# A change to a kernel

A Trainium2 kernel in raw Bass. Each change is traced through the code before it is run; then its result is given, and at the end why.

## The reference

~~~python
import jax, jax.numpy as jnp
from jax import lax
import numpy as np
D_MODEL = 1024
BATCH = 1
SEQ = 1024
DEPTH = 1
DEC_BATCH = 8
DEC_SEQ = 1
PAST_LEN = 4096
PAGE_SIZE = 128
N_HEADS = 8
HEAD_DIM = 64
ATT_DIM = N_HEADS * HEAD_DIM
CONV_DIM = D_MODEL - ATT_DIM
CONV_GROUPS = 8
CONV_WIDTH = 3
Q_BLOCK = 128
EPS = 1e-6
SB_BIAS_INIT = -8.0
PROJ_WIDTHS = (CONV_DIM, CONV_DIM, CONV_DIM, CONV_DIM, ATT_DIM, ATT_DIM, ATT_DIM, ATT_DIM)
PROJ_DIM = 4 * CONV_DIM + 4 * ATT_DIM
kernel_name = "hymba_shortconv_stickbreaking_decode_step"
def _rmsnorm(x, g):
    xf = x.astype(jnp.float32)
    y = xf * lax.rsqrt(jnp.mean(xf * xf, axis=-1, keepdims=True) + EPS)
    return (y * g.astype(jnp.float32)).astype(x.dtype)
def _split_points():
    pts, acc = [], 0
    for w in PROJ_WIDTHS[:-1]:
        acc += w
        pts.append(acc)
    return pts
def _stick_breaking(q, k, v, b_sb, q_pos, k_pos):
    z = jnp.einsum('bqhd,bkhd->bhqk', q, k).astype(jnp.float32) * (HEAD_DIM ** -0.5)
    z = z + b_sb.astype(jnp.float32)[None, :, None, None]
    mask = k_pos[None, :] < q_pos[:, None]
    log_keep = jnp.where(mask, jax.nn.log_sigmoid(-z), 0.0)
    after = lax.cumsum(log_keep, axis=3, reverse=True) - log_keep
    a = jnp.where(mask, jnp.exp(jax.nn.log_sigmoid(z) + after), 0.0)
    return jnp.einsum('bhqk,bkhd->bqhd', a.astype(v.dtype), v)
def _prompt_attend(q, k, v, b_sb):
    B, S, H, Dh = q.shape
    nb = S // Q_BLOCK
    qb = q.reshape(B, nb, Q_BLOCK, H, Dh).transpose(1, 0, 2, 3, 4)
    k_pos = jnp.arange(S, dtype=jnp.int32)
    def block(args):
        q_blk, i = args
        q_pos = i * Q_BLOCK + jnp.arange(Q_BLOCK, dtype=jnp.int32)
        return _stick_breaking(q_blk, k, v, b_sb, q_pos, k_pos)
    o = lax.map(block, (qb, jnp.arange(nb, dtype=jnp.int32)))
    return o.transpose(1, 0, 2, 3, 4).reshape(B, S, H, Dh)
def _sample_attend(q, k, v, b_sb, pool_k, pool_v, page_table):
    Bd, L, H, Dh = q.shape
    past = page_table.shape[1] * pool_k.shape[1]
    past_k = pool_k[page_table].reshape(Bd, past, H, Dh)
    past_v = pool_v[page_table].reshape(Bd, past, H, Dh)
    kk = jnp.concatenate([past_k, k], axis=1)
    vv = jnp.concatenate([past_v, v], axis=1)
    q_pos = past + jnp.arange(L, dtype=jnp.int32)
    k_pos = jnp.arange(past + L, dtype=jnp.int32)
    return _stick_breaking(q, kk, vv, b_sb, q_pos, k_pos)
def _mixer_layer(x, c, conv_prev, attend, w_ada, b_ada, g_pre, w_in, conv_w,
                 g_conv, b_sb, g_attn, w_out, g_post):
    Bsz, L, _ = x.shape
    shift, scale, gate = jnp.split(jax.nn.silu(c) @ w_ada + b_ada, 3, axis=-1)
    h = _rmsnorm(x, g_pre) * (1 + scale[:, None]) + shift[:, None]
    p = h @ w_in
    hc, bc, cc, gc, q, k, v, ga = jnp.split(p, _split_points(), axis=-1)
    u = cc * hc
    u_pad = jnp.concatenate([conv_prev.astype(u.dtype), u], axis=1)
    conv_y = sum(conv_w[i] * u_pad[:, i:i + L] for i in range(CONV_WIDTH))
    new_conv = u_pad[:, L:]
    ya = _rmsnorm(bc * conv_y, g_conv) * jax.nn.silu(gc)
    q = q.reshape(Bsz, L, N_HEADS, HEAD_DIM)
    k = k.reshape(Bsz, L, N_HEADS, HEAD_DIM)
    v = v.reshape(Bsz, L, N_HEADS, HEAD_DIM)
    o = attend(q, k, v, b_sb).reshape(Bsz, L, ATT_DIM)
    yb = _rmsnorm(o, g_attn) * jax.nn.silu(ga)
    m = jnp.concatenate([ya, yb], axis=-1) @ w_out
    y = x + gate[:, None] * _rmsnorm(m, g_post)
    return y, k, v, new_conv
def setup_inputs(seed: int = 0) -> dict:
    key = jax.random.key(seed)
    ks = jax.random.split(key, 20)
    n_pages = PAST_LEN // PAGE_SIZE
    n_used = DEC_BATCH * n_pages
    n_pool = n_used + max(1, n_used // 4)
    f32 = jnp.float32
    D = D_MODEL
    page_table = jax.random.permutation(ks[0], n_pool)[:n_used].reshape(DEC_BATCH, n_pages).astype(jnp.int32)
    return {
        "x_prompt": jax.random.normal(ks[1], (BATCH, SEQ, D), f32),
        "x_sample": jax.random.normal(ks[2], (DEC_BATCH, DEC_SEQ, D), f32),
        "c_prompt": jax.random.normal(ks[3], (BATCH, D), f32),
        "c_sample": jax.random.normal(ks[4], (DEC_BATCH, D), f32),
        "cache_k": jax.random.normal(ks[5], (DEPTH, n_pool, PAGE_SIZE, N_HEADS, HEAD_DIM), f32),
        "cache_v": jax.random.normal(ks[6], (DEPTH, n_pool, PAGE_SIZE, N_HEADS, HEAD_DIM), f32),
        "state_conv": jax.random.normal(ks[7], (DEPTH, DEC_BATCH, CONV_WIDTH - 1, CONV_DIM), f32),
        "page_table": page_table,
        "w_ada": jax.random.normal(ks[8], (DEPTH, D, 3 * D), f32) * (0.5 * D ** -0.5),
        "b_ada": jax.random.normal(ks[9], (DEPTH, 3 * D), f32) * 0.02,
        "g_pre": 1.0 + 0.01 * jax.random.normal(ks[10], (DEPTH, D), f32),
        "w_in": jax.random.normal(ks[11], (DEPTH, D, PROJ_DIM), f32) * D ** -0.5,
        "conv_w": jax.random.normal(ks[12], (DEPTH, CONV_WIDTH, CONV_DIM), f32) * CONV_WIDTH ** -0.5,
        "g_conv": 1.0 + 0.01 * jax.random.normal(ks[13], (DEPTH, CONV_DIM), f32),
        "b_sb": SB_BIAS_INIT + 0.1 * jax.random.normal(ks[17], (DEPTH, N_HEADS), f32),
        "g_attn": 1.0 + 0.01 * jax.random.normal(ks[14], (DEPTH, ATT_DIM), f32),
        "w_out": jax.random.normal(ks[15], (DEPTH, CONV_DIM + ATT_DIM, D), f32) * (CONV_DIM + ATT_DIM) ** -0.5,
        "g_post": 1.0 + 0.01 * jax.random.normal(ks[16], (DEPTH, D), f32),
    }
def reference(x_prompt, x_sample, c_prompt, c_sample, cache_k, cache_v, state_conv,
              page_table, w_ada, b_ada, g_pre, w_in, conv_w, g_conv, b_sb, g_attn, w_out, g_post):
    xp, xs = x_prompt, x_sample
    kp_l, vp_l, cp_l, ks_l, vs_l, cs_l = [], [], [], [], [], []
    for l in range(DEPTH):
        weights = (w_ada[l], b_ada[l], g_pre[l], w_in[l], conv_w[l], g_conv[l],
                   b_sb[l], g_attn[l], w_out[l], g_post[l])
        conv0 = jnp.zeros((xp.shape[0], CONV_WIDTH - 1, CONV_DIM), xp.dtype)
        xp, kp, vp, cp = _mixer_layer(xp, c_prompt, conv0, _prompt_attend, *weights)
        pool_k, pool_v = cache_k[l], cache_v[l]
        attend_s = lambda q, k, v, b, pk=pool_k, pv=pool_v: _sample_attend(q, k, v, b, pk, pv, page_table)
        xs, ksn, vsn, csn = _mixer_layer(xs, c_sample, state_conv[l], attend_s, *weights)
        kp_l.append(kp); vp_l.append(vp); cp_l.append(cp)
        ks_l.append(ksn); vs_l.append(vsn); cs_l.append(csn)
    return (xp, xs, jnp.stack(kp_l), jnp.stack(vp_l), jnp.stack(cp_l),
            jnp.stack(ks_l), jnp.stack(vs_l), jnp.stack(cs_l))
_drawn_inputs = setup_inputs
def setup_inputs(seed=0):
    import zlib
    import numpy as np
    out = dict(_drawn_inputs(seed))
    spreads = {}
    factors = {'g_pre': 4.568, 'g_conv': 8.0, 'b_sb': 7.991, 'g_attn': 8.0, 'g_post': 8.0}
    for name, (base, spread) in spreads.items():
        noise = np.random.default_rng([zlib.crc32(name.encode()), seed]).standard_normal(out[name].shape)
        drawn = base * np.exp(spread * noise) if base else spread * noise
        out[name] = __import__('jax').numpy.asarray(drawn.astype(out[name].dtype))
    for name, factor in factors.items():
        out[name] = (out[name] * factor).astype(out[name].dtype)
    return out
~~~

## The kernel

This version passes the check below. Parts that the changes do not touch are left out, as marked.

~~~python
from contextlib import ExitStack
import concourse.bass as bass
from concourse import mybir
F32 = mybir.dt.float32
BF16 = mybir.dt.bfloat16
F32R = mybir.dt.float32r
I32 = mybir.dt.int32
ALU = mybir.AluOpType
ACT = mybir.ActivationFunctionType
AX_X = mybir.AxisListType.X
P = 128
D = 1024
KT = D // P
SEQ = 1024
TT = SEQ // P
NB = 8
NT = SEQ + NB
NTP = SEQ + 32
CH = NT // 3
HALF = 512
GROUPS = HALF // P
HD = 64
NH = 8
QC = 512
PAGES = 32
NPAIR = PAGES // 2
NQUAD = PAGES // 4
EPS = 1e-6
CLAMP = 40.0
HIDE = -2.0 ** 100
ADA_AT = (8, 16)
OUT_UNITS = 2 * TT
WO_ORDER = [0, 4, 1, 5, 2, 6, 3, 7]
LAST_QUADS = (1, 3, 5, 7, 8, 9)
LAST_PV = 10
SAMPLE_AT = OUT_UNITS - 3
POOL_CONSTS = 9
SLOTS = 32
ACT_SET = "natural_log_exp_and_others"
Q_, K_, V_, GC_, GA_, HC_, CC_, BC_ = range(8)
PART = [4, 5, 6, 3, 7, 0, 2, 1]
PJ = 6
MS = 5
M_KN0, M_KN1, M_KNS, M_CUM0, M_CUM1 = range(MS)
PARTS = [(t, 0, t + 1) for t in range(4)]
for t in range(4, TT):
    PARTS += [(t, t - 3, 4), (t, 0, t - 3)]
UNITS = [(t, b0, nb, h) for t, b0, nb in PARTS for h in range(2)]
NU = len(UNITS)
CARRIED = [u for u, (t, b0, nb, h) in enumerate(UNITS) if t >= 4 and b0 == 0]
CARRIES = [u for u, (t, b0, nb, h) in enumerate(UNITS) if b0 > 0]
R_BA, R_GP, R_CW, R_GC, R_GA, NPAR = 0, 16, 24, 36, 40, 44
LINKS = 8
BATCH = 4
HB = NT // 2
SC = HB // 2
SLABS = ((0, 1), (0, 3), (1, 2))
PIECES = {"open": (((0, 1, range(0, 2)),), ((0, 1, range(2, 4)),), ((0, 5, range(0, 2)),), ((0, 5, range(2, 4)),)),
# ... lines 59 to 62 left out
EARLY = ((), (1, 5), (2, 6), (3, 7, 11), (4, 15), (12, 16), (13, 17))
GATING_AT = {0: 0, 1: 1, 2: 2, 4: 3, 5: 4, 6: 5}
def first_col(u):
    return QC - P * UNITS[u][2]
def pairs_at(slot):
    if slot < 6:
        return (2 * slot, 2 * slot + 1)
    late = [s for s in range(6, SLOTS) if s < 10 or s % 2 or s % 4 == 0]
    return (12 + late.index(slot),) if slot in late else ()
def pieces_at(u):
    i = u // 2
    step, chunk = ("open", "mid")[i] if i < 2 else i % 3, 2 + i // 3
    return [[(chunk + back, j, ks) for back, j, ks in piece] for piece in PIECES[step][2 * (u % 2):2 * (u % 2) + 2]]
def quad_of(slot):
    for parity, slots in ((1, (0, 3, 6, 8, 10, 12, 14, 16)), (0, (20, 22, 24, 26, 28, 30, 32, 33))):
        if slot in slots:
            return parity, slots.index(slot)
    return 0, None
def stick_breaking_mixer(nc, x_prompt, x_sample, c_prompt, c_sample, cache_k, cache_v, state_conv,
# ... lines 82 to 85 left out
    with ctx:
        ctx.enter_context(nc.allow_non_contiguous_dma(reason="per-channel rows of 512 bytes"))
        def sb(name, shape, dt=F32):
            return ctx.enter_context(nc.sbuf_tensor(name, shape, dt))
        def sem(name):
            return ctx.enter_context(nc.semaphore(name))
# ... lines 92 to 121 left out
        zb = sb("zb", [P, NH * PAGES])
        spd = sb("spd", [P, NH * PAGES])
        keep = sb("keep", [P, NH, PAGES])
        apad = sb("apad", [P, BATCH * NH, PAGES])
# ... lines 126 to 136 left out
        ones = sb("ones", [P, 1])
        own = sb("own", [P, NH])
        pick = sb("pick", [P, BATCH])
        par = sb("par", [P, NPAR])
        bsb = sb("bsb", [P, NH])
        rows = sb("rows", [64, D])
        stT = sb("stT", [P, GROUPS, NB, 2])
# ... lines 144 to 147 left out
        kring = ring[:, 0:4096].rearrange("p (s j c) -> p s j c", s=4, j=2)
        vring = ring[:, 4096:8192].rearrange("p (s j c) -> p s j c", s=4, j=2)
        ada_slot = [ring[:, 4096 * i:4096 * (i + 1)].rearrange("p (k c) -> p k c", k=KT) for i in range(2)]
        ada_slot.append(wsl[:, :, :, :].rearrange("p s k c -> p (s k c)").rearrange("p (k c) -> p k c", k=KT))
        def ada_at(n):
            return {0: (0, 1), 1: (1, 1), 2: (2, 1), 3: (1, 2), 4: (0, 2), 5: (1, 3), 7: (1, 4)}[n]
# ... lines 154 to 164 left out
        q_rows = nc.dram_tensor("q_rows", (NB, HALF), F32, kind="Internal").ap()
        gp_row = nc.dram_tensor("gp_row", (1, D), F32, kind="Internal").ap()
        y_parts = nc.dram_tensor("y_parts", (2, GROUPS - 1, P, SEQ), F32, kind="Internal").ap()
        ps = ctx.enter_context(nc.psum_tensor("ps", [P, 8, HALF], F32))
        Z, OB, PJB, DB, MB = 0, 3, 4, 6, 7
        BX, BV, BY = PJB, PJB + 1, MB
        BANK = {1: BX, 2: BX, 5: BV, 3: BV, 6: BY, 7: BY, 4: BY}
# ... lines 172 to 200 left out
        z_full = sem("z_full"); zc_ready = sem("zc_ready"); exp_done = sem("exp_done")
        ln_done = sem("ln_done"); rise_ready = sem("rise_ready")
        scan_done = sem("scan_done"); carry_ready = sem("carry_ready"); lw_ready = sem("lw_ready")
        lwT_full = sem("lwT_full"); last_ready = sem("last_ready")
        a_ready = sem("a_ready"); pv_done = sem("pv_done")
        o_free = sem("o_free")
        prod_ready = sem("prod_ready"); red_done = sem("red_done")
        d_abs = sem("d_abs"); d_exp = sem("d_exp"); d_ln = sem("d_ln"); d_sp = sem("d_sp")
        d_zb = sem("d_zb"); d_rise = sem("d_rise"); d_a = sem("d_a")
        a_clear = sem("a_clear"); d_om = sem("d_om"); d_oT = sem("d_oT"); d_free = sem("d_free")
        s_abs = sem("s_abs"); s_exp = sem("s_exp"); s_ln = sem("s_ln"); s_min = sem("s_min"); silu_done = sem("silu_done")
        s_sig = sem("s_sig"); s_neg = sem("s_neg")
        ob_ready = sem("ob_ready"); bconv_ready = sem("bconv_ready"); sq_done = sem("sq_done")
        group_done = sem("group_done")
        kout = sem("kout"); vout = sem("vout"); out_done = sem("out_done")
        wo_full = [sem(f"wo_full{k}") for k in range(KT)]; xr_full = [sem(f"xr_full{i}") for i in range(4)]
        e_w = sem("e_w"); e_exp = sem("e_exp"); e_ysT = sem("e_ysT")
        ss_ps = sem("ss_ps"); ss_var = sem("ss_var"); ss_rstd = sem("ss_rstd")
        conv_ps = sem("conv_ps"); conv_sb = sem("conv_sb")
        m_ps = sem("m_ps"); ma_ready = sem("ma_ready"); m_ready = sem("m_ready")
        s_ps = sem("s_ps"); s_rows = sem("s_rows"); s_mix = sem("s_mix"); s_sq = sem("s_sq")
        s_var = sem("s_var"); s_rstd = sem("s_rstd"); ys_ready = sem("ys_ready")
        msq = sem("msq"); m_var = sem("m_var"); m_rstd = sem("m_rstd"); y_ready = sem("y_ready")
        y_out = [sem(f"y_out{i}") for i in range(2)]
        tri = av[:, 0, 0:P]
        xs = bcb[0:NB, 0:D]
        cnat = gcb[0:9, 0:D]
        cwk = gab[0:9, 0:D]
        parN = qb[0:NPAR, 0, 0:P]
        stN = qb[0:2 * NB, 1, :].rearrange("p (r c) -> p r c", c=P)
        cT = apad[:, 0:KT, :]
        bb = ub[:, 2:2 + D]
        adaA = prod[:, :, :].rearrange("p a b -> p (a b)")
        adaB = ssa[:, :]
        def wo(k):
            early = {WO_ORDER[0]: qT[:, :], WO_ORDER[1]: kT[:, 0:D],
                     WO_ORDER[2]: wsl[:, 0, :, :].rearrange("p k c -> p (k c)"),
                     WO_ORDER[3]: wsl[:, 1, :, :].rearrange("p k c -> p (k c)"),
                     WO_ORDER[4]: wsl[:, 2, :, :].rearrange("p k c -> p (k c)"),
                     WO_ORDER[5]: rise[:, :, :].rearrange("p h c -> p (h c)")[:, 0:D]}
            return early.get(k, hT[:, k, 0:D])
        def ma(t):
            return (gcb if t % 2 else gab)[:, 0:D]
        def mm_(t):
            return (hcb if t % 2 else bcb)[:, 0:D]
        sA, sB = prod[0:NB, 0, :], prod[0:NB, 1, :]
        def yo(t):
            return (ub if t % 2 else oT)[:, 0:D]
        def tmp_s(b, k):
            return tmp[:, 192 + 32 * b + 8 * k:200 + 32 * b + 8 * k]
        def ada_cols(lo, n):
            return adaA[:, lo:lo + n] if lo < 2048 else adaB[:, lo - 2048:lo - 2048 + n]
        w_v = w_in.rearrange("a (k p) (s g c) -> s g p (a k) c", p=P, s=8, g=GROUPS)
        N_SMALL = 9
        def run_groups(eng, body, last_differs=False):
            for g in range(GROUPS):
                body(g, g == 0, last_differs and g == GROUPS - 1)
        block = ctx.enter_context(nc.Block())
        @block.sync
        def _(sp_e):
            def bcast(ap, n):
                return ap.to_broadcast([P, n])
            ada_v = w_ada.rearrange("a (k p) (n c) -> n p (a k) c", p=P, c=HALF)
            x_v = x_prompt.rearrange("b (h t p) d -> h p (b t) d", p=P, h=2)
            ADA_FREE = {3: 2, 4: 1, 5: 4, 7: 5}
            def load_ada(n, src):
                if n in ADA_FREE:
                    sp_e.wait_ge(ada_ps, ADA_FREE[n])
                slot = ada_at(n)[0]
                sp_e.dma_start(ada_slot[slot], src).then_inc(ada_full[slot], 16)
# ... lines 271 to 287 left out
            sp_e.wait_ge(qs_ps, 1)
            def pair_numbers(seq, r):
                _, numbers = nc.values_load_multi_w_load_instructions(
                    pages[0:1, bass.ds(seq * PAGES + (PAGES - 2 - r), 2)], engines=[mybir.EngineType.SP],
                    min_val=0, max_val=cache_k.shape[1] - 1)
                return numbers
            def load_pair(dst, cache, numbers, full):
                for j in range(2):
                    src = cache[0][bass.ds(numbers[1 - j], 1)].rearrange("a p h d -> (a p) (h d)")
                    sp_e.dma_start(dst[:, j, :], src).then_inc(full, 16)
            wo_v = w_out.rearrange("a (k p) n -> k p (a n)", p=P)
            def load_wo(k):
                sp_e.dma_start(wo(k), wo_v[k]).then_inc(wo_full[k], 16)
            def load_q(g, k):
                sp_e.dma_start(qb[:, k, :], q_rows[bass.ds(2 * g + k, 1), :].to_broadcast([P, HALF])).then_inc(q_full[k], 16)
            def load_v(seq, rr, used):
                numbers = pair_numbers(seq, 2 * rr)
                if used is not None:
                    sp_e.wait_ge(v_used, used)
                load_pair(vring[:, rr % 4], cache_v, numbers, v_full[rr % 4])
            def load_quad(g, first, t):
                parity, quad = quad_of(t)
                if quad is not None and not (first and parity == 1):
                    for rr in (2 * quad, 2 * quad + 1):
                        load_v(2 * g - parity, rr, None if first and quad < 2 else 16 * g - 8 * parity + quad - 1)
            def body(g, first, last):
                if not first:
# ... lines 315 to 355 left out
            def last_values(rrs):
                for rr in rrs:
                    load_v(NB - 1, rr, NQUAD * (NB - 1) + rr // 2 - 1)
# ... lines 359 to 378 left out
            def load_residual(t):
                dst = kring[:, t % 4].rearrange("p j c -> p (j c)")
                if t < TT:
                    sp_e.dma_start(dst, xr_v[t]).then_inc(xr_full[t % 4], 16)
                else:
                    sp_e.dma_start(dst[0:NB, :], x_sample.rearrange("b l d -> (b l) d")).then_inc(xr_full[t % 4], 16)
# ... lines 385 to 416 left out
        def _(pool):
# ... lines 418 to 434 left out
            def decode_scores(g, k, first):
                pool.wait_ge(red_done, 32 * g + 16 * (k + 1))
                if not (first and k == 0):
                    pool.wait_ge(d_a, 2 * g + k)
                pool.tensor_tensor(zb[:, :].rearrange("p (h r) -> p h r", h=NH), zd[:, k],
                                   bsb[:, :].unsqueeze(2).to_broadcast([P, NH, PAGES]), ALU.add).then_inc(d_zb, 1)
            def decode_softplus(g, k):
                pool.wait_ge(d_ln, 2 * g + k + 1)
                pool.wait_ge(d_rise, 2 * g + k + 1)
                pool.tensor_tensor(spd[:, :], spd[:, :], zx[:, :], ALU.add).then_inc(d_sp, 1)
            def silu_min(g, k):
                pool.wait_ge(s_ln, 2 * g + k + 1)
                pool.wait_ge(s_neg, 2 * g + k + 1)
                pool.tensor_tensor(tmp[:, :], neg[:, :], tmp[:, :], ALU.add).then_inc(s_min, 1)
            def silu_mul(g, k):
                pool.wait_ge(s_sig, 2 * g + k + 1)
                pool.tensor_tensor((gab if k else gcb)[:, :], (gab if k else gcb)[:, :], tmp[:, :], ALU.mult)\
                    .then_inc(silu_done, 1)
# ... lines 453 to 526 left out
        def _(act):
            def run(out, in_, func, done, **kw):
                nc.scalar.activation(out, in_, func, **kw).then_inc(done, 1)
# ... lines 530 to 548 left out
            act.dma_start(parN[R_GA:R_GA + 4, :],
                          g_attn.rearrange("a (r c) -> (a r) c", c=P)).then_inc(small_in, 16)
            act.dma_start(bsb[:, :], b_sb.to_broadcast([P, NH])).then_inc(small_in, 16)
            act.dma_start(pages[:, :], page_table.rearrange("(a b) n -> a (b n)", a=1)).then_inc(small_in, 16)
            for t in range(TT):
# ... lines 554 to 561 left out
            def ada_copy(n):
                act.wait_ge(ada_ps, n + 1)
                run(ada_cols(HALF * n, HALF), ps[:, PJB + n % 2, :], ACT.Copy, ada_copied)
# ... lines 565 to 576 left out
            def gate_strips(n):
                act.wait_ge(ada_ps, 5 + n)
                run(ada_cols(HALF * (4 + n), HALF), ps[:, DB, :], ACT.Copy, ada_copied)
            def load_w(g, part, slot):
                act.dma_start(wsl[:, slot, :, :], w_v[PART[part]][bass.ds(g, 1)].rearrange("a p k c -> (a p) k c"))\
                    .then_inc(w_full[slot], 16)
# ... lines 583 to 597 left out
            def evac_v(g, first, c):
                act.wait_ge(pj_full, PJ * g + c + 1)
                src = ps[:, BV if c == 2 else BX, :]
                if c < 2:
                    if c == 0 and not first:
                        act.wait_ge(vout, 16 * g)
                    run(vN[:, 4 * c:4 * (c + 1), :], src.rearrange("p (t c) -> p t c", t=4), ACT.Copy, pj_free)
                else:
                    load_w(g, CC_, 2)
                    run(vS[:, bass.ds(g * P, P)], src[0:NB, 0:P], ACT.Copy, pj_free)
            def evac_b(g, last, c):
                act.wait_ge(pj_full, PJ * g + c + 4)
                if c == 2 and not last:
                    load_w(g + 1, GA_, 3)
                run(bcb[:, CH * c:CH * (c + 1)], ps[:, PJB + c % 2, 0:CH], ACT.Copy, pj_free)
            def evac_st(g, first, last, i, j):
                n, pair, c0 = 6 * g - 2 + i, i // 2, SC * (i % 2)
                src = ps[:, BANK[j], 0:SC]
                scale = {"scale": HD ** -0.5} if pair == 0 else {}
                act.wait_ge(st_full[j], n + 1)
                if j == 1:
                    if not (first and i == 2):
                        act.wait_ge(e_c21, n)
                    run(ps[:, BY, 0:SC], src, ACT.Copy, st_seed)
                if j == 5:
                    if not (first and i == 2):
                        act.wait_ge(d_c22, n)
                    run(p5, src, ACT.Copy, e_p5)
                if j == 6:
                    if not (first and i == 2):
                        act.wait_ge(d_c12, n)
                    run(u2, src, ACT.Copy, e_u2, **scale)
                if j == 2:
                    if i == 1:
# ... lines 632 to 637 left out
                    if i == 5 and not last:
                        load_w(g + 1, K_, 1)
                    run((qT, gcb, hcb)[pair][:, c0:c0 + SC], src, ACT.Copy, e_c11, **scale)
                if j == 4:
                    if i == 1:
# ... lines 643 to 647 left out
                    off = c0 + (2 if pair == 2 else 0)
                    run((kT, gab, ub)[pair][:, off:off + SC], src, ACT.Copy, e_c21)
            def silu_step(g, k, step):
                if step == 0:
# ... lines 652 to 655 left out
                    run(tmp[:, :], (gab if k else gcb)[:, :], ACT.Abs, s_abs)
                    run(neg[:, :], (gab if k else gcb)[:, :], ACT.Relu, s_neg, scale=-1.0)
                elif step == 1:
                    act.wait_ge(s_abs, 2 * g + k + 1)
                    run(tmp[:, :], tmp[:, :], ACT.Exp, s_exp, scale=-1.0)
                else:
                    act.wait_ge(s_exp, 2 * g + k + 1)
                    run(tmp[:, :], tmp[:, :], ACT.Ln, s_ln, bias=1.0)
            def silu_end(g, k):
                act.wait_ge(s_min, 2 * g + k + 1)
                run(tmp[:, :], tmp[:, :], ACT.Exp, s_sig, scale=-1.0)
            def decode_logs(g, k):
                act.wait_ge(d_zb, 2 * g + k + 1)
                run(zx[:, :], zb[:, :], ACT.Abs, d_abs)
                run(spd[:, :], zb[:, :], ACT.Relu, d_rise)
                act.wait_ge(d_abs, 2 * g + k + 1)
                run(zx[:, :], zx[:, :], ACT.Exp, d_exp, scale=-1.0)
                act.wait_ge(d_exp, 2 * g + k + 1)
                run(zx[:, :], zx[:, :], ACT.Ln, d_ln, bias=1.0)
            def key_rows_copy(g, n, first):
                act.wait_ge(ms_full, MS * g + M_KN0 + n + 1)
                if n == 0 and not first:
                    act.wait_ge(group_done, g)
                if n < 2:
                    run(kN[:, 4 * n:4 * (n + 1), :], ps[:, OB, :].rearrange("p (t c) -> p t c", t=4), ACT.Copy, ms_free)
                else:
                    run(kS[:, bass.ds(g * P, P)], ps[0:NB, OB, 0:P], ACT.Copy, ms_free)
            def out_copy(g):
                act.wait_ge(pv_done, NU * g + 8)
                act.wait_ge(kout, 16 * (g + 1))
                run(oT[:, 0:QC], ps[:, OB, :], ACT.Copy, o_free)
            def squares(g, half_):
                if half_ == 0:
                    act.wait_ge(o_free, g + 1)
                    act.wait_ge(ob_ready, g + 1)
                    run(tmp[:, 0:SEQ], oT[:, :], ACT.Square, sq_done)
                else:
                    act.wait_ge(bconv_ready, g + 1)
                    run(neg[:, 0:SEQ], hcb[:, 0:SEQ], ACT.Square, sq_done)
            def decode_a(g, k, first):
                act.wait_ge(ms_free, MS * g + (M_CUM1 if k else M_CUM0) + 1)
                if not (first and k == 0):
                    act.wait_ge(v_used, 16 * g + NQUAD * k)
                seq = 2 * g + k
                heads = lambda n: apad[:, NH * (n % BATCH):NH * (n % BATCH + 1), :]
                if seq:
                    run(heads(seq - 1), keep[:, :, :], ACT.Copy, a_clear, scale=0.0)
                run(heads(seq), zb[:, :].rearrange("p (h r) -> p h r", h=NH), ACT.Exp, d_a)
            def weights(g, u, first):
                act.wait_ge(lwT_full, NU * g + u + 1)
                if not (first and u < 3):
                    act.wait_ge(pv_done, NU * g + u - 2)
                run(av[:, u % 3, 0:P * UNITS[u][2]], ps[:, Z + u % 3, 0:P * UNITS[u][2]], ACT.Exp, a_ready)
            def body(g, first, last):
                for t in range(SLOTS + 1):
                    u = t - 8
                    if 0 <= u < NU:
                        lo, head = first_col(u), UNITS[u][3]
                        act.wait_ge(zc_ready, NU * g + u + 1)
                        if not (first and u < 2):
                            act.wait_ge(lw_ready, NU * g + u - 1)
                        run(rise[:, u % 2, lo:QC], ps[:, Z + u % 3, 0:QC - lo], ACT.Relu, rise_ready,
                            bias=bsh[:, bass.ds(2 * g + head, 1)])
                        z = sp[:, lo:QC]
                        if not (first and u < 1):
                            act.wait_ge(ln_done, NU * g + u)
                        run(z, zc[:, u % 3, lo:QC], ACT.Exp, exp_done)
                        act.wait_ge(exp_done, NU * g + u + 1)
                        run(ps[:, Z + u % 3, 0:QC - lo], z, ACT.Ln, ln_done, bias=1.0)
                    if u >= 1:
                        weights(g, u - 1, first)
                    if first and t < 6:
                        evac_qk(g, t)
                    if t == (6 if first else 0):
                        evac_v(g, first, 0)
                    if not first and t < 7:
                        for i, j in ((), ((0, 1), (0, 5)), ((0, 2), (0, 6)), (), ((0, 4), (1, 1), (1, 5)),
                                     ((1, 2), (1, 6)), ())[t]:
# ... lines 734 to 777 left out
            for n in range(OUT_UNITS):
# ... lines 779 to 783 left out
                if n == SAMPLE_AT + 1:
                    act.wait_ge(s_ps, 1)
                    for strip in range(4):
                        run((sB if strip // 2 else sA)[:, HALF * (strip % 2):HALF * (strip % 2 + 1)],
                            ps[32 * strip:32 * strip + NB, DB, :], ACT.Copy, s_rows)
                if t >= 2 and j == 0:
                    act.wait_ge(m_ready, 2 * t - 2)
                act.wait_ge(m_ps, n + 1)
                run(ma(t)[:, half_cols], ps[:, 2 * (n % 3), :], ACT.Copy, ma_ready, scale=rs[:, t:t + 1])
                act.wait_ge(m_ready, n + 1)
                if t >= 2 and j == 0:
                    act.wait_ge(m_var, t - 1)
                col = 24 + 2 * (t % 2) + j
                run(ma(t)[:, half_cols], mm_(t)[:, half_cols], ACT.Square, msq, scale=1.0 / 32.0,
                    accum_out=ss[:, col:col + 1])
                if n == SAMPLE_AT + 1:
# ... lines 800 to 802 left out
        def _(v):
            links = [0]
            def link(ins, base=None):
                links[0] += 1
                ins.then_inc(step_dve, 1)
                v.wait_ge(step_dve, links[0] if base is None else base + links[0])
            v.memset(ones[:, :], 1.0).then_inc(dve_const, 1)
            v.memset(nones[:, :], -1.0).then_inc(dve_const, 1)
            v.memset(apad[:, :, :], 0.0).then_inc(dve_const, 1)
            v.memset(hT[:, :, SEQ:NTP], 0.0).then_inc(dve_const, 1)
            v.memset(ub[:, 0:2], 0.0).then_inc(dve_const, 1)
            v.memset(ssb[:, :], 0.0).then_inc(dve_const, 1)
            v.memset(keep[:, :, :], 1.0).then_inc(dve_const, 1)
            v.memset(rise[:, :, QC:QC + 1], 0.0).then_inc(dve_const, 1)
            v.memset(naught[:, :], 0.0).then_inc(dve_const, 1)
            v.wait_ge(dve_const, 9)
            v.memset(keep[:, :, 0:1], 0.0).then_inc(dve_const, 1)
            v.wait_ge(pool_const, POOL_CONSTS)
            v.tensor_reduce(e32[:, :], ident[:, :].rearrange("p (a i) -> p i a", a=4), AX_X, ALU.add)\
# ... lines 822 to 833 left out
            v.wait_ge(cT_full, 1)
            v.tensor_copy(cT[:, :, 0:9], ps[:, MB, 0:9 * KT].rearrange("p (k c) -> p k c", k=KT)).then_inc(cT_copied, 1)
            v.wait_ge(par_full, 1)
            v.tensor_copy(par[:, :], ps[:, DB, 0:NPAR]).then_inc(par_copied, 1)
            v.tensor_copy(stT[:, :, :, :], ps[:, DB, 64:64 + 64].rearrange("p (g b w) -> p g b w", g=GROUPS, b=NB))\
                .then_inc(par_copied, 1)
# ... lines 840 to 869 left out
            PRO = links[0]
            def gates(n):
# ... lines 872 to 875 left out
                v.wait_ge(gate_ps, 2 * n + 1)
                v.tensor_tensor(gps[:, cols], ps[0:NB, DB, :], bb[0:NB, cols], ALU.add).then_inc(gate_step, 1)
                v.wait_ge(gate_step, gs + 1)
                v.tensor_tensor(gps[:, cols], gps[:, cols], gp[0:NB, cols], ALU.mult).then_inc(gate_step, 1)
# ... lines 880 to 887 left out
            def channel_sums():
                b11, b12 = hT[:, 0:4, 0:HB], hT[:, 0:4, HB:NT]
                b21, b22 = hT[:, 4:8, 0:HB], hT[:, 4:8, HB:NT]
                v.wait_ge(h_ready, 1 + 3 * KT)
                v.tensor_tensor(T1, b12, b11, ALU.subtract).then_inc(t_sum, 1)
                v.tensor_tensor(T3, b22, b12, ALU.subtract).then_inc(t_sum, 1)
                v.wait_ge(t_sum, 2)
                v.tensor_tensor(T2, b22, T1, ALU.subtract).then_inc(t_sum, 1)
                v.wait_ge(t_sum, 3)
                v.tensor_tensor(T4, b21, T2, ALU.subtract).then_inc(t_sum, 1)
# ... lines 898 to 915 left out
            def body(g, first, last):
                links[0] = 0
                base = PRO + g * LINKS
                def lk(ins):
                    link(ins, base)
                def decode_log_weights(k):
                    v.wait_ge(ms_full, MS * g + (M_CUM1 if k else M_CUM0) + 1)
                    v.wait_ge(d_sp, 2 * g + k + 1)
                    bank = BV if k else BX
                    tot = ps[:, bank, 256:512]
                    lk(v.tensor_tensor_scan(tot, keep[:, :, :].rearrange("p h r -> p (h r)"), tot, 0.0, ALU.mult, ALU.add))
                    zbh = zb[:, :].rearrange("p (h r) -> p h r", h=NH)
                    lk(v.tensor_tensor(zbh[:, :, 1:PAGES], tot.rearrange("p (h r) -> p h r", h=NH)[:, :, 0:PAGES - 1],
                                       zbh[:, :, 1:PAGES], ALU.add))
                    v.tensor_tensor(zb[:, :], ps[:, bank, 0:256], zb[:, :], ALU.add).then_inc(ms_free, 1)
                for t in range(SLOTS):
                    u = t - 8
# ... lines 933 to 966 left out
                lk(v.tensor_tensor(ub[:, 2:2 + NT], ub[:, 2:2 + NT], hcb[:, :], ALU.mult))
                tap = lambda w: par[:, bass.ds(R_CW + 4 * w + g, 1)]
                lk(v.tensor_scalar(hcb[:, 0:SEQ], ub[:, 2:2 + SEQ], tap(2), None, ALU.mult))
                lk(v.scalar_tensor_tensor(hcb[:, 0:SEQ], ub[:, 1:1 + SEQ], tap(1), hcb[:, 0:SEQ], ALU.mult, ALU.add))
# ... lines 971 to 982 left out
                if step == 2:
                    v.tensor_tensor_scan(last2[:, ::-1], naught[:, ::-1], ub[:, SEQ:SEQ + 2][:, ::-1], 0.0, ALU.mult, ALU.add)\
                        .then_inc(last_ready, 1)
                    v.wait_ge(last_ready, g + 1)
                    v.tensor_copy(tail[:, bass.ds(g, 1), :].rearrange("p a s -> p (a s)"), last2[:, :])
                    v.tensor_copy(samp[:, 0, bass.ds(g, 1), :].rearrange("p a s -> p (a s)"), ub[:, 2 + SEQ:2 + NT])
                    v.tensor_copy(samp[:, 2, bass.ds(g, 1), :].rearrange("p a s -> p (a s)"), gcb[:, SEQ:NT])
                    v.tensor_copy(samp[:, 3, bass.ds(g, 1), :].rearrange("p a s -> p (a s)"), gab[:, SEQ:NT])
                    v.wait_ge(pj_free, PJ * g + 6)
                    v.tensor_copy(samp[:, 1, bass.ds(g, 1), :].rearrange("p a s -> p (a s)"), bcb[:, SEQ:NT])
                    v.tensor_tensor(hcb[:, 0:SEQ], hcb[:, 0:SEQ], bcb[:, 0:SEQ], ALU.mult).then_inc(bconv_ready, 1)
                    v.wait_ge(bconv_ready, g + 1)
                if step == 3:
                    v.scalar_tensor_tensor(conv, hcb[:, 0:SEQ], par[:, bass.ds(R_GC + g, 1)], gcb[:, 0:SEQ],
                                           ALU.mult, ALU.mult).then_inc(part_ready, 1)
                if step == 4:
                    v.wait_ge(sq_done, 2 * g + 1)
                    v.tensor_tensor(ssb[:, :], ssb[:, :], tmp[:, 0:SEQ], ALU.add)
                if step == 5:
                    v.wait_ge(sq_done, 2 * g + 2)
                    v.tensor_tensor(ssa[:, :], ssa[:, :], neg[:, 0:SEQ], ALU.add).then_inc(group_done, 1)
                    v.wait_ge(group_done, g + 1)
            def own_heads(batch):
                v.wait_ge(v_used, NQUAD * BATCH * (batch + 1))
                v.tensor_tensor(om[:, :].rearrange("p (h d) -> p h d", h=NH),
                                ps[:, DB, :].rearrange("p (h d) -> p h d", h=NH),
                                own[:, :].unsqueeze(2).to_broadcast([P, NH, HD]), ALU.mult).then_inc(d_om, 1)
            def own_heads_copy(batch):
                v.wait_ge(d_oT, batch + 1)
                v.tensor_copy(osT[:, :, BATCH * batch:BATCH * (batch + 1)],
                              ps[:, DB, 0:GROUPS * BATCH].rearrange("p (c q) -> p c q", c=GROUPS)).then_inc(d_free, 1)
            def reduce_pair(g, t):
                v.wait_ge(prod_ready, 32 * g + t + 1)
                r = 2 * (t % 16)
                v.tensor_reduce(zd[:, t // 16, :, r:r + 2],
                                prod[:, t % 2].rearrange("p (j h d) -> p h j d", j=2, h=NH), AX_X, ALU.add)\
                    .then_inc(red_done, 1)
            def clamp(g, u, first):
                lo, h = first_col(u), UNITS[u][3]
                v.wait_ge(z_full, NU * g + u + 1)
                if not (first and u < 3):
                    v.wait_ge(lwT_full, NU * g + u - 2)
                v.tensor_scalar(zc[:, u % 3, lo:QC], ps[:, Z + u % 3, 0:QC - lo],
                                bsb[:, bass.ds(2 * g + h, 1)], CLAMP, ALU.add, ALU.min).then_inc(zc_ready, 1)
            def log_weights(g, u, first):
                h = UNITS[u][3]
                lo, par_ = first_col(u), u % 2
                back = lambda ap: ap[:, ::-1]
                v.wait_ge(rise_ready, NU * g + u + 1)
                v.wait_ge(ln_done, NU * g + u + 1)
                start, sums = 0.0, ps[:, Z + u % 3, 0:QC - lo]
                if u in CARRIED:
                    v.wait_ge(carry_ready, len(CARRIED) * g + CARRIED.index(u) + 1)
                    start = carry[:, h:h + 1]
                v.tensor_tensor_scan(back(sums), back(rise[:, par_, lo + 1:QC + 1]), back(sums),
                                     start, ALU.add, ALU.add).then_inc(scan_done, 1)
                v.wait_ge(scan_done, NU * g + u + 1)
                if u in CARRIES:
                    v.tensor_scalar(carry[:, h:h + 1], sums[:, 0:1], rise[:, par_, 0:1], None, ALU.add)\
                        .then_inc(carry_ready, 1)
                v.tensor_tensor(zc[:, u % 3, lo:QC], zc[:, u % 3, lo:QC], sums, ALU.subtract)\
                    .then_inc(lw_ready, 1)
            def out_copy(g):
                v.wait_ge(pv_done, NU * (g + 1))
                v.wait_ge(o_free, g + 1)
                v.tensor_copy(oT[:, QC:2 * QC], ps[:, OB, :]).then_inc(ob_ready, 1)
                v.wait_ge(ob_ready, g + 1)
# ... lines 1050 to 1054 left out
            def lk(ins):
                link(ins, base)
            v.wait_ge(ss_ps, 1)
            v.tensor_scalar(ss[:, 0:16], ps[:, MB, 0:16], 1.0 / HALF, EPS, ALU.mult, ALU.add).then_inc(ss_var, 1)
            def decode_rows():
                own_heads_copy(1)
                v.wait_ge(d_free, NB // BATCH)
                blk = lambda k: tmp[:, 32 * k:32 * k + 32].rearrange("p (g b) -> p g b", g=GROUPS)
                chan = lambda row: par[:, row:row + GROUPS].unsqueeze(2).to_broadcast([P, GROUPS, NB])
                lk(v.tensor_tensor(blk(2), stT[:, :, :, 0], chan(R_CW), ALU.mult))
                lk(v.tensor_tensor(blk(4), stT[:, :, :, 1], chan(R_CW + 4), ALU.mult))
# ... lines 1066 to 1075 left out
                v.wait_ge(conv_ps, 1)
                lk(v.tensor_copy(om[0:NB, :], ps[0:NB, DB, :]))
                v.tensor_copy(qb[0:2, 0, :], ps[0:2, MB, :]).then_inc(conv_sb, 1)
            def decode_mean():
                v.wait_ge(ss_ps, 2)
                v.tensor_scalar(ss[0:NB, 16:18], ps[0:NB, MB, 16:18], 1.0 / HALF, EPS, ALU.mult, ALU.add)\
                    .then_inc(ss_var, 1)
            def sample_mix():
                v.wait_ge(ss_rstd, 2)
                v.wait_ge(s_rows, 4)
                lk(v.tensor_scalar(sA, sA, rs[0:NB, 16:17], None, ALU.mult))
                v.scalar_tensor_tensor(sA, sB, rs[0:NB, 17:18], sA, ALU.mult, ALU.add).then_inc(s_mix, 1)
            def sample_var():
                v.wait_ge(s_sq, 1)
                v.tensor_scalar(ss[0:NB, 22:23], ss[0:NB, 28:29], EPS, None, ALU.add).then_inc(s_var, 1)
            def sample_out():
                v.wait_ge(s_rstd, 1)
                lk(v.scalar_tensor_tensor(sA, sA, rs[0:NB, 22:23], gps, ALU.mult, ALU.mult))
                v.wait_ge(xr_full[TT % 4], 16 * (TT // 4 + 1))
                v.tensor_tensor(sA, sA, kring[0:NB, TT % 4].rearrange("p j c -> p (j c)"), ALU.add).then_inc(ys_ready, 1)
# ... lines 1096 to 1133 left out
        def _(pe):
            def mm(out, l, r, start, stop):
                return nc.tensor.matmul(out, l, r, start=start, stop=stop, skip_group_check=True)
            pe.wait_ge(pool_const, POOL_CONSTS)
# ... lines 1138 to 1148 left out
            def strips(bank, lhs, n):
                slot, fill = ada_at(n)
                pe.wait_ge(ada_full[slot], 16 * fill)
                for k in range(KT):
                    j = k % 4
                    last = mm(ps[32 * j:32 * j + 32, bank, :], lhs(k), ada_slot[slot][:, k, :], k < 4, k >= 4)
                return last
            def ada(n):
                if n >= 2:
                    pe.wait_ge(ada_copied, n - 1)
                strips(PJB + n % 2, lambda k: cT[:, k, :], n).then_inc(ada_ps, 1)
            ada(0)
            ada(1)
# ... lines 1162 to 1182 left out
            pe.wait_ge(par_copied, 2)
            strips(DB, lambda k: hT[:, k, SEQ:NTP], 4).then_inc(qs_ps, 1)
            pe.wait_ge(ada_copied, 4)
            def gate_strips(n):
                if n:
                    pe.wait_ge(gate_step, 3)
                else:
                    pe.wait_ge(qs_copied, 2)
                strips(DB, lambda k: cT[:, k, :], 5 + 2 * n).then_inc(ada_ps, 1)
            def gate_sums(n):
                pe.wait_ge(ada_copied, 5 + n)
                mm(ps[0:NB, DB, :], e32[:, 1:9], ada_cols(2048 + HALF * n, HALF), True, True).then_inc(gate_ps, 1)
                mm(ps[:, OB, :], e32[:, 0:1].to_broadcast([P, P]), ada_cols(2048 + HALF * n, HALF), True, True)\
                    .then_inc(gate_ps, 1)
            def body(g, first, last_):
                def project_qk(m):
                    part, chunk = divmod(m, 3)
                    if part == Q_:
                        pe.wait_ge(h_ready, 1 + KT * (chunk + 1))
                    if chunk == 0:
                        pe.wait_ge(w_full[part], 16)
                    if m >= 2:
                        pe.wait_ge(qk_free, m - 1)
                    for k in range(KT):
                        last = mm(ps[:, PJB + m % 2, 0:CH], wsl[:, part, k, :], hT[:, k, CH * chunk:CH * (chunk + 1)],
                                  k == 0, k == KT - 1)
                    last.then_inc(qk_full, 1)
# ... lines 1210 to 1298 left out
                def misc_ready(n):
                    if not (first and n == 0):
                        pe.wait_ge(ms_free, MS * g + n)
                def query_rows():
                    pe.wait_ge(qs_copied, 1)
                    mm(ps[0:NB, DB, :], e32[:, 0:NB], qsP, True, True).then_inc(qs_ps, 1)
                def cumulate(k):
                    misc_ready(M_CUM1 if k else M_CUM0)
                    pe.wait_ge(d_sp, 2 * g + k + 1)
                    if k:
                        pe.wait_ge(pj_free, PJ * g + 5)
                    else:
                        pe.wait_ge(e_c11, 6 * g + 1)
                    bank = BV if k else BX
                    mm(ps[:, bank, 0:256], ntri[:, :].bitcast(F32), spd[:, :], True, True)
                    mm(ps[:, bank, 256:512], nones[:, 0:1].to_broadcast([P, P]), spd[:, :], True, True).then_inc(ms_full, 1)
                def page_values(t):
                    parity, quad = quad_of(t)
                    if quad is None or (first and parity == 1):
                        return
                    value_quad(2 * g - parity, quad)
# ... lines 1320 to 1337 left out
                def turn(u):
                    lo, nb = first_col(u), UNITS[u][2]
                    pe.wait_ge(lw_ready, NU * g + u + 1)
                    for j in range(nb):
                        last = nc.tensor.transpose(ps[:, Z + u % 3, P * j:P * (j + 1)],
                                                   zc[:, u % 3, lo + P * j:lo + P * (j + 1)], ident[:, :])
                    last.then_inc(lwT_full, 1)
                def outputs(u):
# ... lines 1346 to 1353 left out
                    for j in range(nb):
                        for h in range(2):
                            o = mm(ps[HD * h:HD * (h + 1), OB, cols], vN[:, b0 + j, HD * h:HD * (h + 1)],
                                   av[:, (u + h) % 3, P * j:P * (j + 1)],
                                   j == 0 and (t < 4 or b0 > 0), j == nb - 1 and b0 == 0)
# ... lines 1359 to 1375 left out
                for t in range(8):
# ... lines 1377 to 1391 left out
                    if first and t == 6:
                        mm(ps[:, BY, 0:SC], ident[:, :], hT[:, 0, 0:SC], True, True)
                    if t == 7:
                        key_rows(0)
# ... lines 1396 to 1403 left out
                        scores(u)
                    if u % 2 == 0 and u >= 4:
                        outputs(u - 4)
                    page_values(t)
                    if u < NU:
                        for i, j, ks in pieces_at(u)[0]:
                            product(i, j, ks)
                    else:
                        project_b(u - NU, range(0, 4))
                    if 1 <= u <= NU:
                        turn(u - 1)
                    if u == NU:
                        product(5, 4)
                    if u < NU:
                        for i, j, ks in pieces_at(u)[1]:
                            product(i, j, ks)
                    else:
                        project_b(u - NU, range(4, KT))
                    if t == 13:
                        cumulate(0)
                    if t in (8, 10):
                        key_rows(t // 2 - 3)
                    if t == 18 and g == 2:
                        heads_T(0)
                outputs(NU - 2)
                project_b(2)
                cumulate(1)
            def value_quad(seq, quad):
                if quad == 0:
                    pe.wait_ge(d_a, seq + 1)
                    if seq:
                        pe.wait_ge(a_clear, seq)
                    if seq == BATCH:
                        pe.wait_ge(d_free, 1)
                for rr in (2 * quad, 2 * quad + 1):
                    pe.wait_ge(v_full[rr % 4], v_fill(seq, rr))
                for j in range(4):
                    rr = 2 * quad + j // 2
                    last = mm(ps[32 * j:32 * (j + 1), DB, :], apad[:, :, 4 * quad + j], vring[:, rr % 4, j % 2, :],
                              seq % BATCH == 0 and quad == 0, seq % BATCH == BATCH - 1 and quad == NQUAD - 1)
                last.then_inc(v_used, 1)
            def v_fill(seq, rr):
                return 32 * (4 * seq + rr // 4 + 1)
            def heads_T(batch):
                pe.wait_ge(d_om, batch + 1)
                for c in range(GROUPS):
                    last = mm(ps[:, DB, BATCH * c:BATCH * (c + 1)], om[:, P * c:P * (c + 1)], pick[:, :], True, True)
                last.then_inc(d_oT, 1)
            run_groups(pe, body)
            def conv_rows():
                pe.wait_ge(d_free, NB // BATCH)
                for c in range(GROUPS):
                    nc.tensor.transpose(ps[0:NB, DB, P * c:P * (c + 1)], samp[:, 0, c, :], ident[:, :])
                pe.wait_ge(ss_var, 1)
                for c in range(GROUPS):
                    last = nc.tensor.transpose(ps[0:2, MB, P * c:P * (c + 1)], tail[:, c, :], ident[:, :])
                last.then_inc(conv_ps, 1)
            def decode_sums():
                pe.wait_ge(conv_sb, 1)
                pe.wait_ge(e_exp, 1)
                for b in range(2):
                    for c in range(GROUPS):
                        last = mm(ps[0:NB, MB, 16 + b:17 + b], tmp[:, 32 * b + 8 * c:32 * b + 8 * c + 8], ones[:, 0:1],
                                  c == 0, c == GROUPS - 1)
                last.then_inc(ss_ps, 1)
            def out_unit(n, ks):
                t, j = divmod(n, 2)
                for k in ks:
                    for b in range(2):
                        if n == 0:
                            pe.wait_ge(wo_full[GROUPS * b + k], 16)
                            pe.wait_ge(part_in, 32 * (GROUPS - 1))
                        last = mm(ps[:, 2 * (n % 3) + b, :], yT[:, GROUPS * b + k, P * t:P * (t + 1)],
                                  wo(GROUPS * b + k)[:, HALF * j:HALF * (j + 1)], k == 0, k == GROUPS - 1)
                if k == GROUPS - 1:
                    last.then_inc(m_ps, 1)
            def sample_unit():
                pe.wait_ge(e_ysT, 2)
                for k in range(GROUPS):
                    for b in range(2):
                        for j in range(2):
                            strip = 32 * (2 * b + j)
                            last = mm(ps[strip:strip + NB, DB, :], tmp_s(b, k),
                                      wo(GROUPS * b + k)[:, HALF * j:HALF * (j + 1)], k == 0, k == GROUPS - 1)
                last.then_inc(s_ps, 1)
# ... lines 1489 to 1498 left out
            for b, src in enumerate((ssa, ssb)):
                for t in range(TT):
                    last = mm(ps[:, MB, 8 * b + t:8 * b + t + 1], src[:, P * t:P * (t + 1)], ones[:, 0:1], True, True)
            last.then_inc(ss_ps, 1)
            value_quad(NB - 1, 0)
# ... lines 1504 to 1518 left out
_INS = ["x_prompt", "x_sample", "c_prompt", "c_sample", "cache_k", "cache_v", "state_conv", "page_table",
        "w_ada", "b_ada", "g_pre", "w_in", "conv_w", "g_conv", "b_sb", "g_attn", "w_out", "g_post"]
_OUTS = [(1, SEQ, D), (NB, 1, D), (1, 1, SEQ, NH, HD), (1, 1, SEQ, NH, HD), (1, 1, 2, HALF),
         (1, NB, 1, NH, HD), (1, NB, 1, NH, HD), (1, NB, 2, HALF)]
def kernel(**inputs):
    import numpy as _np
# ... lines 1525 to 1530 left out
    for name in _INS:
        a = _np.ascontiguousarray(inputs[name])
        arrays[f"in_{name}_dram"] = a
        args.append(nc.dram_tensor(f"in_{name}_dram", a.shape, _mybir.dt.from_np(a.dtype), kind="ExternalInput").ap())
    for i, shape in enumerate(_OUTS):
        args.append(nc.dram_tensor(f"out_{i}_dram", shape, _mybir.dt.float32, kind="ExternalOutput").ap())
# ... lines 1537 to 1540 left out
~~~

## The check

Each version is built for the chip and then run in the instruction-level simulator with its race detector on. The run must end, and the outputs must be finite and agree with the reference within bounds. A version can fail by a data race, a semaphore race, a deadlock, NaN or inf, wrong values, a read of memory that it has not written, or a refusal by the build. The simulator fills memory that was never written with NaN and refuses most reads of bytes that still belong to an earlier tile.

## Change 1, to the kernel above

~~~diff
--- before.py
+++ after.py
@@ -228,7 +228,7 @@
         cwk = gab[0:9, 0:D]
         parN = qb[0:NPAR, 0, 0:P]
         stN = qb[0:2 * NB, 1, :].rearrange("p (r c) -> p r c", c=P)
-        cT = apad[:, 0:KT, :]
+        cT = apad[:, NH * (BATCH - 1):NH * BATCH, :]
         bb = ub[:, 2:2 + D]
         adaA = prod[:, :, :].rearrange("p a b -> p (a b)")
         adaB = ssa[:, :]
@@ -697,10 +697,11 @@
                 if not (first and k == 0):
                     act.wait_ge(v_used, 16 * g + NQUAD * k)
                 seq = 2 * g + k
-                heads = lambda n: apad[:, NH * (n % BATCH):NH * (n % BATCH + 1), :]
-                if seq:
-                    run(heads(seq - 1), keep[:, :, :], ACT.Copy, a_clear, scale=0.0)
-                run(heads(seq), zb[:, :].rearrange("p (h r) -> p h r", h=NH), ACT.Exp, d_a)
+                lo = NH * (BATCH - 1 - seq % BATCH)
+                if seq == BATCH:
+                    for q in range(BATCH - 1):
+                        run(apad[:, NH * q:NH * (q + 1), :], keep[:, :, :], ACT.Copy, a_clear, scale=0.0)
+                run(apad[:, lo:lo + NH, :], zb[:, :].rearrange("p (h r) -> p h r", h=NH), ACT.Exp, d_a)
             def weights(g, u, first):
                 act.wait_ge(lwT_full, NU * g + u + 1)
                 if not (first and u < 3):
@@ -1010,7 +1011,8 @@
             def own_heads_copy(batch):
                 v.wait_ge(d_oT, batch + 1)
                 v.tensor_copy(osT[:, :, BATCH * batch:BATCH * (batch + 1)],
-                              ps[:, DB, 0:GROUPS * BATCH].rearrange("p (c q) -> p c q", c=GROUPS)).then_inc(d_free, 1)
+                              ps[:, DB, 0:GROUPS * BATCH].rearrange("p (c q) -> p c q", c=GROUPS)[:, :, ::-1])\
+                    .then_inc(d_free, 1)
             def reduce_pair(g, t):
                 v.wait_ge(prod_ready, 32 * g + t + 1)
                 r = 2 * (t % 16)
@@ -1431,15 +1433,15 @@
             def value_quad(seq, quad):
                 if quad == 0:
                     pe.wait_ge(d_a, seq + 1)
-                    if seq:
-                        pe.wait_ge(a_clear, seq)
                     if seq == BATCH:
+                        pe.wait_ge(a_clear, BATCH - 1)
                         pe.wait_ge(d_free, 1)
                 for rr in (2 * quad, 2 * quad + 1):
                     pe.wait_ge(v_full[rr % 4], v_fill(seq, rr))
+                rows_ = NH * (BATCH - seq % BATCH)
                 for j in range(4):
                     rr = 2 * quad + j // 2
-                    last = mm(ps[32 * j:32 * (j + 1), DB, :], apad[:, :, 4 * quad + j], vring[:, rr % 4, j % 2, :],
+                    last = mm(ps[32 * j:32 * j + rows_, DB, :], apad[:, 0:rows_, 4 * quad + j], vring[:, rr % 4, j % 2, :],
                               seq % BATCH == 0 and quad == 0, seq % BATCH == BATCH - 1 and quad == NQUAD - 1)
                 last.then_inc(v_used, 1)
             def v_fill(seq, rr):
~~~

### Trace

1. The hunks in order.
 - `cT` moves from `apad[:, 0:KT, :]` (heads 0..7) to `apad[:, 24:32, :]`. The shape stays [128, 8, 32].
 - `decode_a` (ACT): the clear of the previous slot at each sequence goes. Three clears occur at `seq == BATCH` only, and the Exp lands at `lo = 8 * (3 - seq % 4)`. This touches `apad`, `keep`, `zb`, `a_clear`, `d_a`.
 - `own_heads_copy` (DVE): the PSUM source from bank `DB` is read with its last dim reversed. It touches `osT` and `d_free`.
 - `value_quad` (PE): the `a_clear` wait becomes one wait for 3 at seq 4. The matmul shrinks to `rows_ = 8 * (4 - seq % 4)` columns and output partitions.

2. `cT` first. Does anything need it zeroed outside columns 0..8? `v.memset(apad[:, :, :], 0.0)` covers all 32 heads, then `v.wait_ge(dve_const, 9)` comes before `v.tensor_copy(cT[:, :, 0:9], ...)`. Columns 9..31 of heads 24..31 are zero as before, and `strips` reads `cT[:, k, :]` by name, so the move carries over. Who overwrites `cT`? Sequence 0 has lo = 8*3 = 24, so Exp writes `apad[:, 24:32, :]`, exactly the bytes of `cT`, all 8 x 32 of them. Sequence 0 covered `cT` in the old layout too, at heads 0..7.
 Are the PE reads of `cT` finished by then? ACT waits `ms_free`, which DVE raises after `ms_full` from `cumulate(0)`. That is a PE matmul issued in the group body, after the ada and gate strips, and matmuls complete in program order. The write is ordered.

3. Zeros needed by sequence 0. rows_ = 32, so `apad[:, 0:32, col]` is read with heads 0..23 expected to be zero. The DVE memset wrote them, and no printed line writes them before sequence 1. The order memset to PE runs through DVE's `ms_free`, ACT's wait, then `d_a` >= 1. No stale `cT` remains, since it sits at 24..31.

4. The loop by hand, with strip base 32j:
 - seq 0: Exp at heads 24..31, rows 0..31, start at quad 0. Rows 24..31 get seq 0, the others 0.
 - seq 1: Exp at 16..23, rows_ = 24. Heads 0..15 are still zero, rows 16..23 accumulate seq 1, and rows 24..31 are not written.
 - seq 2: Exp at 8..15, rows_ = 16. Heads 0..7 are zero.
 - seq 3: Exp at 0..7, rows_ = 8.
 Old probabilities of earlier sequences lie at heads at or above rows_, outside the stationary operand, so no clear is needed within a batch.
 - seq 4: heads 0..23 hold seq 1..3. The loop q = 0, 1, 2 clears 0..7, 8..15, 16..23. Exp goes to 24..31 over seq 0, and rows_ = 32.
 - seq 7: Exp at 0..7, rows_ = 8, in `value_quad(NB - 1, ...)`.
 The arithmetic holds for both batches.

5. Do the three clears race with reads or with each other's successors? At g = 2, k = 0 ACT waits `v_used` >= 16*2 + 0 = 32, which is four sequences of eight quads, so every matmul reading those heads has completed. The earlier Exp writes to heads 0..23 are ordered by the same chain, since those matmuls waited on `d_a`. The clears and the Exp at 24..31 are disjoint. Sequence 5's Exp at 16..23 overwrites a cleared region on the same engine. Is its completion ordered? ACT waits `v_used` >= 40, and the PE quads of seq 4 came after `pe.wait_ge(a_clear, BATCH - 1)`. Sequences 6 and 7 follow likewise. `keep` is finite 0/1, so scale 0.0 gives 0.

6. Semaphore counts. `a_clear` receives 3 increments in all, from ACT alone, and the wait for 3 needs all of them. `d_a` still rises once per sequence, so Pool's wait for 2g+k and PE's wait for seq+1 stand. Can the new wait close a cycle? The clears need `v_used` 32. PE has issued seq 3's quads by slot 16 of g = 2 and runs seq 4's quad 0 at slot 20, with no wait back on it. Any left-out wait on `a_clear` cannot be judged.

7. Is an output of 24, 16 or 8 partitions at 32j legal? The start partition stays 0/32/64/96, which fixes the column tile, and the size stays inside one quadrant. `sample_unit` issues 8-row outputs at the same four starts. The stationary operand is `apad[:, 0:rows_, col]`: dim 0 is the partitions, then one stride of 32 elements. The K = 128 rows are unchanged.

8. Written bits. The Trainium skill, on the PSUM page, says a `first_mm` clears a whole bank by quadrants written, and that a narrower write sets bits on inactive partitions while leaving their data. The only start is at seq % 4 == 0, quad 0, with 32 rows in each strip, so every quadrant is cleared and fully written first. Later narrow matmuls have no start and accumulate where bits are set. Rows above `rows_` keep their data, where the old code added zero. Can a stale partition be accumulated? The narrower ranges nest inside the first one, so no.

9. The stop flag now covers only rows 0..7 of each strip, yet `own_heads` reads all 128. The same page says `last_mm` behaves as 0x0 and a synchronised read midway is allowed. `mm` also passes `skip_group_check=True`. The read is ordered by `v_used` >= 32 * (batch + 1).

10. Does the reversed layout reach `osT` correctly? Partition 32j + 8s + h holds sequence 3 - s of the batch. The head index is still p mod 8, so `own` selects the same diagonal. The old layout needed `pick` to gather slot s from (p mod 32) // 8, so `heads_T` now gives column q = sequence 3 - q. The copy reads column 3 - b into `osT` column 4*batch + b, sequence 4*batch + b. Batch 0 gets 0..3 and batch 1 gets 4..7.

11. Is the operand sound? `[:, :, ::-1]` on the [128, 4, 4] view gives steps 4 and -1 from element 3. The last block ends at element 12, inside the 16 written by `heads_T`. It is an fp32 PSUM read by VectorE, output to SBUF. `log_weights` already reads PSUM with a negative step. The increment of `d_free` stays on this copy, so seq 4's start in `DB` still follows it.

12. Weighing: zeros, accumulation nesting, ordering and un-reversal all close. The riskiest new access is seq 5's Exp over a region cleared on the same engine without a direct wait, closed by `v_used` >= 40 behind PE's `a_clear` >= 3. Next are the partial-quadrant accumulates, closed by the 32-row start. The version is expected to pass. What remains open is a left-out line that uses `apad` or `a_clear` directly.

Verdict before the run: it passes the check (chance of passing: 90 in 100).

### Result

The version passed the check. It also gave the right result on a Trainium2 chip.

## Why change 1 passed

A near version gave wrong values:

~~~text
output 0 (1, 1024, 1024): relative error 1.879e-05 (under 2e-2 is asked for); farthest at (0, 221, 987): 6.979116916656494 for 6.9767889976501465
output 1 (8, 1, 1024): relative error 2.471e-01 (under 2e-2 is asked for); farthest at (3, 0, 273): 11.923351287841797 for 0.7325618863105774
output 2 (1, 1, 1024, 8, 64): relative error 9.023e-07 (under 2e-2 is asked for); farthest at (0, 0, 942, 5, 40): -14.072622299194336 for -14.072657585144043
output 3 (1, 1, 1024, 8, 64): relative error 8.420e-07 (under 2e-2 is asked for); farthest at (0, 0, 189, 4, 13): -16.617013931274414 for -16.616981506347656
[cut]
~~~

From that version to this one:

~~~diff
--- before.py
+++ after.py
@@ -229,5 +229,5 @@
         parN = qb[0:NPAR, 0, 0:P]
         stN = qb[0:2 * NB, 1, :].rearrange("p (r c) -> p r c", c=P)
-        cT = apad[:, 0:KT, :]
+        cT = apad[:, NH * (BATCH - 1):NH * BATCH, :]
         bb = ub[:, 2:2 + D]
         adaA = prod[:, :, :].rearrange("p a b -> p (a b)")
~~~

The change drops the per-sequence clears, so sequences 0 to 2 rely on heads below their own slot still being zero. `cT` aliases `apad` and holds nine nonzero columns, from `v.tensor_copy(cT[:, :, 0:9], ...)`. What keeps this right is `cT = apad[:, NH * (BATCH - 1):NH * BATCH, :]`: heads 24 to 31, which sequence 0's Exp overwrites completely, since `lo` is 24.

The near version left `cT` at heads 0 to 7. Sequences 0, 1 and 2 read `apad[:, 0:rows_, ...]` with `rows_` 32, 24 and 16, so all three multiply the leftover values in page columns 0 to 8 into rows 0 to 7 of each strip. Those rows are sequence 3's slot, and its Exp replaces heads 0 to 7 only afterwards. The sum in bank `DB` is already spoilt. The message fits: output 1 is farthest off at `(3, 0, 273)`, while the prompt outputs printed are accurate. Sequences 4 to 7 are clean of it: sequence 3's Exp has already replaced all of heads 0 to 7, heads 0 to 23 are cleared at `seq == BATCH`, and sequence 4's quad 0 starts the sum in `DB` afresh.

In the kernel before the change, sequence 0's Exp used `heads(0)`, heads 0 to 7, exactly where `cT` then stood. The deciding rule comes from the code: a stationary column meant to add nothing must hold zero.

The trace in hindsight. The forecast was right. Steps 2 and 3 decided it: sequence 0's Exp covers "exactly the bytes of `cT`", and "No stale `cT` remains, since it sits at 24..31". Step 12 names sequence 5's Exp as the riskiest access, but the near version failed at the placement that step 3 closes. Step 2's place of the gate strips before `cumulate(0)` rests on left-out call sites, and step 10 infers `pick` from the old layout. The pass and the chip's right result settle the reversed copy and the narrow accumulates for the tested inputs, and the doubt about an unseen `apad` or `a_clear` user.

To carry over. When a change removes clears of a buffer and relies on its initial zeros instead, list every alias that wrote to it earlier, and check that each aliased byte is overwritten or excluded before the first read that expects zero.
